# Two-layer network trunk: S5 scan, attention branches, gated merge and MLP

A Trainium2 kernel in Tile, and a series of changes to it. Each change is traced through the code, then its result is given.

For each of two layers the kernel normalises 512 tokens of width 1024, projects them, runs an S5 state-space branch and attention branches, merges these under tanh gates, and applies an MLP with a squared ReLU. Most weights arrive in pieces through the `wr` tiles and are split into F32R high and low parts (`wh`, `wl`), so that TensorE can form near-fp32 products in PSUM banks tagged `mm`; other PSUM banks are tagged `s`, `t`, `y` and `q`. S5 operators are prepared on VectorE and TensorE, written to DRAM tiles such as `kd`, and read back per quarter of the groups in `s5_quarter`. Python generators in `self.bg` interleave this background work with the projections through `tick` and `drain`. Tile dependencies order the engines, slot counts bound each tag, and `self.after` adds scheduling edges behind chosen earlier instructions.

## The inputs

The reference program's inputs, by name, type and shape:

~~~text
x: float32 [1, 512, 1024]
positions: int32 [1, 512]
norm_mix: float32 [2, 1024]
w_in: float32 [2, 1024, 5528]
nsa_cmp_pos: float32 [2, 2, 32, 64]
nsa_cmp_w1: float32 [2, 2, 2048, 128]
nsa_cmp_w2: float32 [2, 2, 128, 64]
swa_sinks: float32 [2, 8]
s5_a_re: float32 [2, 32, 64]
s5_a_im: float32 [2, 32, 64]
s5_log_dt: float32 [2, 32]
s5_b_re: float32 [2, 32, 64, 16]
s5_b_im: float32 [2, 32, 64, 16]
s5_c_re: float32 [2, 32, 16, 64]
s5_c_im: float32 [2, 32, 16, 64]
s5_d: float32 [2, 512]
s5_glu_w: float32 [2, 512, 512]
s5_glu_b: float32 [2, 512]
w_branch_a: float32 [2, 512, 1024]
w_branch_b: float32 [2, 512, 1024]
w_branch_c: float32 [2, 512, 1024]
w_out: float32 [2, 1024, 1024]
norm_mlp: float32 [2, 1024]
w_mlp_up: float32 [2, 1024, 4096]
w_mlp_down: float32 [2, 4096, 1024]
norm_final: float32 [1024]
~~~

## The kernel

This version passes the check below. Parts that the changes do not touch are left out, as marked.

~~~python
import math
from contextlib import ExitStack, contextmanager
import numpy as np
import concourse.bass as bass
import concourse.tile as tile
from concourse import mybir
F32 = mybir.dt.float32
F32R = mybir.dt.float32r
AF = mybir.ActivationFunctionType
OP = mybir.AluOpType
AX = mybir.AxisListType
PSUM = bass.MemoryType.PSUM
DRAM = bass.MemoryType.DRAM
L, S, D = 2, 512, 1024
KT = D // 128
TT = S // 128
NEG = -1e38
STB = 0
NG = 4
ORDER = ("s5_u", None, "project_qb", "project_qa"), ("s5_u", None, "project_qb", "project_qa")
PD = 9, 16, 7
NP = 8
EPS = 1e-6
C_MA = 0
C_MB = 512
C_MC = 768
C_IF = 896
C_E = 928
C_SG = 944
C_NSG = 945
C_HPI = 946
C_N = 948
# ... lines 33 to 50 left out
def bcast_rows(ap1d, n):
    return bass.AP(tensor=ap1d.tensor, offset=ap1d.offset, ap=[[0, 128], [1, n]])
class Trunk:
    def __init__(self, ctx, tc, I, out, layers=L, dbg=None):
# ... lines 55 to 58 left out
        self.cp = ent(tc.tile_pool(name="cp", bufs=1))
        self.wp = ent(tc.tile_pool(name="wp", bufs=3))
        self.hp = ent(tc.tile_pool(name="hp", bufs=1))
        self.dr = ent(tc.tile_pool(name="dr", bufs=1, space=DRAM))
    def dump(self, name, ap):
        if name in self.dbg:
            self.nc.sync.dma_start(self.dbg[name], ap)
    @contextmanager
    def after(self, pins):
        with ExitStack() as s:
            for i in pins:
                s.enter_context(self.tc.issue_after(i.ins))
            yield
    def spawn(self, gen, delay=1):
        item = [delay, gen]
        self.bg.append(item)
        return item
    def advance(self, item):
        try:
            item[0] = next(item[1]) or 1
        except StopIteration:
            self.bg.remove(item)
    def tick(self):
        for item in list(self.bg):
            item[0] -= 1
            if item[0] <= 0:
                self.advance(item)
    def drain(self, *items):
        for item in items or list(self.bg):
            while item in self.bg:
                self.advance(item)
    @contextmanager
    def banks(self, **bufs):
        with self.tc.tile_pool(name="ps", bufs=1, reuse_waits="tile", space=PSUM) as p:
            self.ps, self.nb = p, bufs
            yield
    def bank(self, tag):
        return self.ps.tile([128, 512], F32, name="b_" + tag, tag=tag, bufs=self.nb[tag])
    def raw(self, src, a, b):
        raw = self.wp.tile([128, a, b], F32, name="wr", tag="wr", bufs=2)
        self.nc.sync.dma_start(raw, src)
        return raw
    def piece(self, src, a, b, eng=None):
        if eng == "add":
            return self.split_add(src, self.raw(src, a, b))
        return self.split(self.raw(src, a, b), eng)
    def split_add(self, src, raw):
        nc = self.nc
        hi = self.wp.tile(raw.shape, F32R, name="wh", tag="wh", bufs=3)
        lo = self.wp.tile(raw.shape, F32R, name="wl", tag="wl", bufs=3)
        nc.scalar.activation(lo, raw, AF.Copy, scale=-1.0)
        nc.scalar.copy(hi, raw)
        nc.gpsimd.dma_start(lo, src, accum_op=OP.add)
        return hi, lo
    def split(self, raw, eng=None):
        nc = self.nc
        hi = self.wp.tile(raw.shape, F32R, name="wh", tag="wh", bufs=3)
        lo = self.wp.tile(raw.shape, F32R, name="wl", tag="wl", bufs=3)
        nc.scalar.copy(hi, raw)
        (eng or nc.vector).tensor_tensor(lo, raw, hi.bitcast(F32), op=OP.subtract)
        return hi, lo
    def mm3(self, out, a, b, start, stop):
        (ah, al), (bh, bl) = a, b
# ... lines 122 to 125 left out
    def setup(self):
        nc, I = self.nc, self.I
        self.c = c = self.cp.tile([128, C_N], F32, name="consts")
        self.ident = self.cp.tile([128, 128], F32, name="ident")
# ... lines 130 to 134 left out
        self.mhalf = self.cp.tile([128, 1], F32, name="mhalf")
        nc.vector.memset(self.mhalf, -0.5)
        self.hpi = self.cp.tile([128, 1], F32, name="hpi")
        nc.vector.memset(self.hpi, math.pi / 2)
    def reduce_angle(self, pool, ang, n, name):
        nc = self.nc
        k = pool.tile([128, n], F32, name=name + "_k")
# ... lines 142 to 155 left out
    def rope_tables(self):
        nc, I = self.nc, self.I
        cp = self.cp
        self.rcos = cp.tile([128, TT, 2, 32], F32, name="rcos")
        self.rsin = cp.tile([128, TT, 2, 32], F32, name="rsin")
        with self.tc.tile_pool(name="rt", bufs=1) as p:
            pi = p.tile([128, TT], mybir.dt.int32, name="posi")
            nc.sync.dma_start(pi, I["pos"])
            pf = p.tile([128, TT], F32, name="posf")
            nc.vector.tensor_copy(pf, pi)
            ang = p.tile([128, TT, 32], F32, name="ang")
# ... lines 167 to 170 left out
            cs = p.tile([128, TT, 32], F32, name="rpc")
            sn = p.tile([128, TT, 32], F32, name="rps")
# ... lines 173 to 177 left out
    def norm_begin(self, p, row):
        g = p.tile([128, 2, 512], F32, name="gainb")
        self.nc.sync.dma_start(g, bcast_rows(row, D).rearrange("p (c n) -> p c n", c=2))
        self.npool, self.ngain, self.nstat = p, g, [None] * TT
    def norm_sum(self, t, c, a=0, z=512):
        nc = self.nc
        if c == 0:
            self.nstat[t] = self.cp.tile([128, 7], F32, name="nst", tag="nst", bufs=4)
        st = self.nstat[t]
        junk = self.npool.tile([128, 512], F32, name="nj", tag="nj", bufs=1)
# ... lines 188 to 202 left out
    def norm_half(self, t, c, r, xg=None):
        if xg is None:
            xg = self.npool.tile([128, 512], F32, name="xg", tag="xg", bufs=4)
        self.xg_done = self.nc.vector.scalar_tensor_tensor(xg, self.x[t][:, c * 512:(c + 1) * 512], r, self.ngain[:, c], op0=OP.mult, op1=OP.mult)
        return xg
    def new_h(self):
        self.h = [self.hp.tile([128, KT, S], F32R, name=n, tag=n, bufs=1) for n in ("hh", "hl")]
        return self.h
# ... lines 211 to 214 left out
    def norm_last(self, xg):
        r = self.norm_rstd(TT - 1)
        self.xlast = [self.norm_half(TT - 1, c, r, xg[:, c]) for c in range(2)]
    def last_tile(self, b, mm, xg):
        nc = self.nc
        t = TT - 1
# ... lines 221 to 233 left out
    def y_pool(self):
        self.yp_cm = self.tc.tile_pool(name="yp", bufs=1, side="right", reuse_waits="tile")
        self.yp = self.yp_cm.__enter__()
    def last_turn(self, tag):
        self.pins = [self.norm_turn(TT - 1, c, self.xlast[c], tag) for c in range(2)][1]
# ... lines 239 to 246 left out
    def first_norm(self, pa):
        nc, I, tc = self.nc, self.I, self.tc
        ctx = ExitStack()
        xp, p = (ctx.enter_context(tc.tile_pool(name=n, bufs=1, reuse_waits="tile")) for n in ("xp", "nrm"))
        self.x = [xp.tile([128, D], F32, name=f"x{t}") for t in range(TT)]
# ... lines 252 to 260 left out
        w = p.tile([128, 512], F32R, name="warm")
# ... lines 262 to 266 left out
        def gained(t):
            with self.after(self.pins):
# ... lines 269 to 271 left out
                xg.append([self.norm_half(t, c, r) for c in range(2)])
        def lead(t):
            if t < 2:
                with self.after([self.pow_done]):
# ... lines 276 to 294 left out
    def s5_init(self, l, p):
        nc, I = self.nc, self.I
        V = nc.vector
        Q = nc.gpsimd
        self.r8 = self.cp.tile([128, 32], F32, name="r8", tag="r8", bufs=2)
        def t32(name):
            return p.tile([128, 32], F32, name=name)
        aa = p.tile([128, 2, 32], F32, name="s5a")
# ... lines 303 to 312 left out
        G3 = p.tile([128, 3, 6, 32], F32, name="G3", tag="gx", bufs=1)
        GA, GC, GS = (G3[:, i] for i in range(3))
# ... lines 315 to 321 left out
        PR = p.tile([128, 9, 32], F32, name="PR")
        PI = p.tile([128, 9, 32], F32, name="PI")
        T1, T2 = (p.tile([128, 4, 32], F32, name=n) for n in ("T1", "T2"))
# ... lines 325 to 361 left out
    def s5_prep(self, l, init=None):
# ... lines 363 to 365 left out
        V = nc.vector
        pins = ExitStack()
        with tc.tile_pool(name="prep", bufs=1, side="right", reuse_waits="tile") as p:
            pins.enter_context(self.after(self.pins))
            PR, PI, co_r, co_i, GC, GS, T1, T2, cmul = init[0] if init else list(self.s5_init(l, p))[1]
            PH = p.tile([128, 2, 2, 8, 32], F32, name="PH")
# ... lines 372 to 384 left out
            def load(q):
                bc = p.tile([128, 4, 8, 16], F32, name="bc", bufs=nl)
                LQ.dma_start(bc, I["s5bc"][l, q])
                ed = p.tile([128, 8, 16], F32, name="ed", bufs=nl)
                LQ.dma_start(ed, bcast_rows(I["s5_d"][l, q * 128:(q + 1) * 128], 128).rearrange("p (g h) -> p g h", g=8))
                loaded.append((bc, ed))
            LQ = nc.sync
            ZI = p.tile([128, 8, 144], F32, name="ZI")
            nc.scalar.copy(ZI[:, :, 0:128], self.ident[:, None, :].to_broadcast([128, 8, 128]))
            load(0)
            pins.close()
            yield PD[1]
            for q in range(4):
                pins.enter_context(self.after(self.pins))
                gs = slice(8 * q, 8 * q + 8)
                kd = self.dr.tile([16, 8, 15, 16], F32, name=f"kd{l}{q}")
                win_d = self.dr.tile([128, 8, 128], F32, name=f"win{l}{q}")
                m_d = self.dr.tile([128, 8, 128], F32, name=f"md{l}{q}")
                cs_d = self.dr.tile([128, 2, 8, 64], F32, name=f"cs{l}{q}")
                self.s5d.append((kd, win_d, m_d, cs_d))
                nc.gpsimd.dma_start(kd[:, :, 8:15, :].rearrange("h g a b -> h g (a b)"), self.c[0:16, None, C_MA:C_MA + 112].to_broadcast([16, 8, 112]))
                bc, ed = loaded.pop(0)
                Y1, Y2, Z1, Z2 = (bc[:, i] for i in range(4))
                V.tensor_scalar(Y2, Y2, self.nsg, None, op0=OP.mult)
                V.tensor_scalar(ZI[:, :, 128:144], Z1, self.sg, None, op0=OP.mult)
                sh = [128, 8, 16]
                cr_b = co_r[:, gs, None].to_broadcast(sh)
                ci_b = co_i[:, gs, None].to_broadcast(sh)
                XX = p.tile([128, 576], F32, name="XX", tag="gx", bufs=1)[:, 0:512].rearrange("p (a b g h) -> p a b g h", a=2, b=2, g=8)
                X, TX = XX[:, 0], XX[:, 1]
# ... lines 415 to 421 left out
                def powers(u, e0, name, sign=OP.add):
                    o = p.tile([128, 8, 8, 16], F32, name=name, tag="pw", bufs=2)
                    tm = p.tile([128, 8, 8, 16], F32, name=name + "t", tag="pw", bufs=2)
                    pr, pi = (x[:, e0:e0 + 8, gs].rearrange("p e g -> p g e")[:, :, :, None].to_broadcast(s4) for x in (PR, PI))
                    u1, u2 = (x[:, :, None, :].to_broadcast(s4) for x in u)
                    V.tensor_tensor(o, u1, pr, op=OP.mult)
                    V.tensor_tensor(tm, u2, pi, op=OP.mult)
                    V.tensor_tensor(o, o, tm, op=sign)
                    return o
                wp_ = powers((X[:, 0], X[:, 1]), 1, "wpn")
                E = p.tile([128, 2, 8, 8, 8], F32, name="E", tag="E", bufs=nb)
                Et = p.tile([128, 8, 8, 8], F32, name="Et", bufs=nb)
# ... lines 434 to 449 left out
                wi = p.tile([128, 8, 128], F32, name="wi", bufs=1)
                for g0 in (0, 3, 6):
                    n = min(3, 8 - g0)
                    bk = self.bank("t")
                    for i in range(n):
                        nc.tensor.matmul(bk[:, i * 144:(i + 1) * 144], wp_[:, g0 + i].rearrange("p s h -> p (s h)"), ZI[:, g0 + i], start=True, stop=True)
                    b3 = bk[:, 0:144 * n].rearrange("p (g c) -> p g c", g=n)
                    gn = slice(g0, g0 + n)
                    nc.scalar.copy(wi[:, gn], b3[:, :, 0:128])
                    V.tensor_tensor(ed[:, gn], ed[:, gn], b3[:, :, 128:144], op=OP.add)
                nc.sync.dma_start(bass.AP(tensor=kd.tensor, offset=kd.offset, ap=[[16, 8], [1920, 16], [240, 8], [1, 16]]), ed)
                nc.scalar.dma_start(win_d, wi)
                mo = powers((ZI[:, :, 128:144], Z2), 0, "mo", OP.subtract)
                nc.gpsimd.dma_start(m_d, mo.rearrange("p g s h -> p g (s h)"))
                yield 1
    def proj_tok(self, h, src, n, evac, stride=False, eng=None, lead=None, pre=()):
        nc = self.nc
        hh, hl = h
        part = lambda a, kt, ts: a[kt][:, ts] if isinstance(a, list) else a[:, kt, ts]
        banks = [self.bank("mm") for _ in range(TT)]
        ws = {}
        order = [(kp, t) for kp in range(4) for t in range(TT)]
        if lead:
            order[0:2 * TT] = [(kp, t) for a in (0, 2) for kp in range(2) for t in (a, a + 1)]
        for kp, t in order:
            if lead and kp == 0:
                lead(t)
            if kp < len(pre):
                ws[kp] = pre[kp]
            if kp not in ws:
                with self.after(self.turned[0] if lead and kp < 2 else []):
                    ws[kp] = self.piece(src[kp], 2, n, eng)
            w = ws[kp]
            ts = slice(t, S, TT) if stride else slice(t * 128, (t + 1) * 128)
            for a, b in ((hh, 0), (hl, 0), (hh, 1)):
                for k in range(2):
                    kt = 2 * kp + k
                    nc.tensor.matmul(banks[t][:, 0:n], part(a, kt, ts), w[b][:, k], start=kt == 0 and b == 0 and a is hh, stop=kt == KT - 1 and b == 1)
            self.tick()
        for t in range(TT):
            evac(t, banks[t])
    def resident(self, pool, src, n=4):
        nc = self.nc
        hi, lo = [], []
        for kp in range(n):
            raw = self.wp.tile([128, 2, 512], F32, name="wr", tag="wr", bufs=2)
            nc.sync.dma_start(raw, src[kp])
            for k in range(2):
                h = pool.tile([128, 512], F32R, name="ah", tag="ah", bufs=self.nres)
                o = pool.tile([128, 512], F32R, name="al", tag="al", bufs=self.nres)
# ... lines 500 to 507 left out
    def rope(self, pool, ps, t, out, shape):
        nc = self.nc
        n = int(np.prod(shape))
        a = pool.tile([128, *shape, 2, 32], F32, name="ropa", tag="ropa", bufs=1)
        b = pool.tile([128, *shape, 2, 32], F32, name="ropb", tag="ropb", bufs=1)
# ... lines 513 to 521 left out
    def mixing(self, l, h):
        tc = self.tc
        with ExitStack() as right:
            def pool(name, side="right"):
                return tc.tile_pool(name=name, bufs=1, side=side, reuse_waits="tile")
# ... lines 527 to 530 left out
            z = [yp.tile([128, 4, S], F32R, name=n, tag=t) for n, t in (("zh", "yh"), ("zl", "yl"))]
            with pool("qkv", "left") as self.qkv:
                with pool("pj", "left") as pj, self.banks(mm=4, s=1, t=1, y=2), ExitStack() as left:
                    merged = self.q_pools(right, pool)
                    prep = []
                    if l == 0:
                        pa = pool("pa")
                        *start, init = self.first_norm(pa.__enter__())
                    else:
                        start = [lambda t: t == TT - 1 and self.last_turn("y")]
                    self.project_init(l, pj)
                    if l == 0:
                        prep.append(self.spawn(self.s5_prep(0, init), PD[0]))
                    self.project_kv01(l, h, pj, *start)
                    self.project_kv2(l, h, pj)
                    for f in ORDER[l]:
                        if f is None:
                            if prep:
                                self.drain(*prep)
                                pa.__exit__(None, None, None)
                            s5w = left.enter_context(pool("s5w", "left"))
                            self.spawn(self.s5(l, z, s5w), 5)
                        else:
                            getattr(self, f)(l, h, pj)
                    ng = 0
                    while self.bg and ng < KT:
                        for _ in self.gate_first(l, 2, ng, h, merged):
                            self.tick()
                        ng += 1
                    self.drain()
                    yc = self.glu(l, z, s5w)
                    for ct in range(ng, NG):
                        for _ in self.gate_first(l, 2, ct, h, merged):
                            pass
# ... lines 565 to 568 left out
                yb = [self.ybp.tile([128, 4, S], F32R, name=n, tag=n) for n in ("ybh", "ybl")]
                with pool("att", "left") as p, self.banks(mm=2, s=2, t=2, q=1, y=1):
# ... lines 571 to 573 left out
                    self.dump(f"ya{l}", ya[0].bitcast(F32))
                    for _ in fill:
                        pass
                    for _ in self.merge(l, 0, h, ya, merged, p):
                        pass
            with self.banks(mm=8):
                return self.w_out(l)
    def q_pools(self, right, pool):
        merged = right.enter_context(pool("mp")).tile([128, KT, S], F32, name="merged")
        self.qp = right.enter_context(pool("qp"))
        return merged
    def s5_u(self, l, h, p):
        u = []
        def evac_u(s, b):
            if s == 0:
                self.drain(self.cmp)
                u.append(p.tile([128, 2112], F32, name="u", tag="cu")[:, 0:2048].rearrange("p (g s h) -> p g s h", g=32, s=4))
            self.nc.scalar.copy(u[0][:, :, s, :], b.rearrange("p (g h) -> p g h", g=32))
        self.proj_tok(h, self.I["wu"][l], 512, evac_u, stride=True, eng="add" if l == 0 else None)
        self.u = u[0]
    def s5(self, l, z, p):
        q = [self.s5_quarter(l, i, z, p) for i in range(4)]
        next(q[0])
        yield 2
        next(q[0])
        yield 3
        for i in range(1, 4):
            next(q[i])
            yield 2
            next(q[i - 1])
            yield 3
            next(q[i - 1], None)
            next(q[i])
            yield 3
        yield 3
        next(q[3])
        yield 3
        next(q[3], None)
    def s5_quarter(self, l, q, z, p):
        nc = self.nc
        V = nc.vector
        zh, zl = z
        kd, win_d, m_d, cs_d = self.s5d[q]
        win = p.tile([128, 8, 128], F32, name="win", bufs=1)
        tp = p.tile([128, 8, 128], F32, name="tp", bufs=1)
        cst = p.tile([128, 2, 8, 64], F32, name="cst", bufs=1)
        nc.gpsimd.dma_start(win, win_d)
        nc.gpsimd.dma_start(cst, cs_d)
        win_k = bass.AP(tensor=kd.tensor, offset=kd.offset, ap=[[16, 8], [1920, 16], [240, 8], [1, 128]])
        nc.gpsimd.dma_start(tp, win_k)
        cosT, sinS = cst[:, 0], cst[:, 1]
        U = p.tile([128, 8, 64], F32, name="U", bufs=2)
        b = self.bank("t")
        for i in range(4):
            nc.tensor.transpose(b[:, i * 128:(i + 1) * 128], self.u[:, 8 * q + 2 * i:8 * q + 2 * i + 2], self.ident)
        b5 = b.rearrange("p (i c two) -> p i c two", i=4, two=2)
        for par in range(2):
            for hb in range(2):
                f = nc.scalar.copy
                f(U[64 * hb:64 * hb + 64, par::2, :], b5[64 * par:64 * par + 64, :, :, hb])
        yield
        mt = p.tile([128, 8, 128], F32, name="mt", bufs=1)
        nc.gpsimd.dma_start(mt, m_d)
        b1 = self.bank("s")
        for g in range(8):
            nc.tensor.matmul(b1[:, g * 64:(g + 1) * 64], win[:, g], U[:, g], start=True, stop=True)
        bo = [self.bank("y") for _ in range(2)]
        for g in range(8):
            nc.tensor.matmul(bo[g // 4][0:64, (g % 4) * 128:(g % 4 + 1) * 128], U[:, g], tp[:, g], start=g % 4 == 0, stop=False, skip_group_check=True)
        A, B, G = (p.tile([128, 8, 64], F32, name="s" + n, tag="sw", bufs=4) for n in ("A", "B", "G"))
        b13 = b1.rearrange("p (g c) -> p g c", g=8)
        for k in (0, 64):
            nc.scalar.copy(B[k:k + 64], b13[64 - k:128 - k])
        V.tensor_tensor(A, b13, cosT, op=OP.mult)
        V.tensor_tensor(B, B, sinS, op=OP.mult)
        V.tensor_tensor(A, A, B, op=OP.add)
        for g in range(8):
            r = self.r8[:, 8 * q + g:8 * q + g + 1].to_broadcast([128, 64])
            V.tensor_tensor_scan(G[:, g], r, A[:, g], initial=0.0, op0=OP.mult, op1=OP.add)
        nc.gpsimd.memset(A[:, :, 0:1], 0.0)
        for k in (0, 64):
            V.tensor_tensor(B[k:k + 64, :, 0:63], G[64 - k:128 - k, :, 0:63], sinS[64 - k:128 - k, :, 0:63], op=OP.mult)
        V.tensor_tensor(A[:, :, 1:64], G[:, :, 0:63], cosT[:, :, 0:63], op=OP.mult)
        V.tensor_tensor(A[:, :, 1:64], A[:, :, 1:64], B[:, :, 0:63], op=OP.add)
        yield
        y2 = p.tile([64, 8, 8, 16], F32, name="y2", bufs=1)
        for k in range(2):
            for g in range(4):
                nc.tensor.matmul(bo[k][0:64, g * 128:(g + 1) * 128], A[:, 4 * k + g], mt[:, 4 * k + g], start=False, stop=g == 3, skip_group_check=True)
            nc.scalar.copy(y2[:, :, 4 * k:4 * k + 4, :], bo[k][0:64].rearrange("p (g s h) -> p s g h", g=4, s=8))
        yield
        bz = self.bank("t")
        for s in range(8):
            nc.tensor.transpose(bz[:, s * 64:(s + 1) * 64], y2[:, s].rearrange("p g h -> p (g h)"), self.ident[0:64, 0:64])
        t1 = p.tile([128, S], F32, name="gt1", tag="gt", bufs=2)
        nc.scalar.activation(t1, bz, AF.Gelu_apprx_tanh)
        nc.scalar.copy(zh[:, q], t1)
        self.z_done = V.tensor_tensor(zl[:, q], t1, zh[:, q].bitcast(F32), op=OP.subtract)
    def glu(self, l, z, p):
        nc, I = self.nc, self.I
        V = nc.vector
        zh, zl = z
        gb = p.tile([128, 4], F32, name="gb")
# ... lines 677 to 687 left out
        for ct in range(4):
            t1 = p.tile([128, S], F32, name="gl1", tag="gt", bufs=2)
            t2 = p.tile([128, S], F32, name="gl2", tag="gt", bufs=2)
# ... lines 691 to 693 left out
            src = t2.rearrange("p (j c) -> p c j", j=8)[:, :, ::-1]
            oh = zh[:, ct].rearrange("p (c j) -> p c j", j=8)
            ol = zl[:, ct].rearrange("p (c j) -> p c j", j=8)
            nc.scalar.activation(oh, src, AF.Copy, scale=0.5)
            V.scalar_tensor_tensor(ol, src, 0.5, oh.bitcast(F32), op0=OP.mult, op1=OP.subtract)
        return zh, zl
    def fill(self, l, h, yc, yb, merged, p, ng):
        for ct in range(ng, KT):
            yield from self.gate_first(l, 2, ct, h, merged, "add")
        yield from self.merge(l, 2, h, yc, merged, p, True, eng="add")
        while not self.b_done:
            yield 0
        yield from self.merge(l, 1, h, yb, merged, p, eng="add")
    def gate(self, l, br, ct, h, eng):
        w = self.piece(self.I["wg"][l, br, ct], 8, 128, eng)
        b = self.bank("mm")
        for kt in range(KT):
            self.mm3(b, (w[0][:, kt], w[1][:, kt]), (h[0][:, kt], h[1][:, kt]), kt == 0, kt == KT - 1)
            if kt % 2:
                yield 1.28
        return b
    def gate_first(self, l, br, ct, h, merged, eng=None):
        b = yield from self.gate(l, br, ct, h, eng)
        self.nc.scalar.activation(merged[:, ct], b, AF.Tanh, scale=0.5)
    def merge(self, l, br, h, y, merged, pool, first=False, eng=None):
        nc, I = self.nc, self.I
        for cp_ in range(4):
            w2 = self.piece(I["wp"][l, br, cp_], 8, 128, eng)
            for ci in range(2):
                ct = 2 * cp_ + ci
                if not first:
                    t = pool.tile([128, S], F32, name="mgt", tag="mgt", bufs=2)
                    b = yield from self.gate(l, br, ct, h, eng)
                    nc.scalar.activation(t, b, AF.Tanh, scale=0.5)
                bp = self.bank("mm")
                for kt in range(4):
                    self.mm3(bp, (w2[0][:, 4 * ci + kt], w2[1][:, 4 * ci + kt]), (y[0][:, kt], y[1][:, kt]), kt == 0, kt == 3)
                    if kt % 2:
                        yield 1.28
                if first:
                    nc.vector.scalar_tensor_tensor(merged[:, ct], merged[:, ct], 1.0, bp, op0=OP.add, op1=OP.mult)
                else:
                    nc.vector.scalar_tensor_tensor(t, t, 1.0, bp, op0=OP.add, op1=OP.mult)
                    nc.vector.tensor_tensor(merged[:, ct], merged[:, ct], t, op=OP.add)
                if br == 0:
                    mh = self.qp.tile([128, S], F32R, name=f"mh{ct}", tag="q", bufs=8)
                    if ct % 4 == 0:
                        ml4 = self.ybp.tile([128, 4, S], F32R, name=f"ml{ct}", tag=("ybh", "ybl")[ct // 4])
                    ml = ml4[:, ct % 4]
                    nc.scalar.activation(mh, merged[:, ct], AF.Copy, scale=0.5)
                    nc.vector.scalar_tensor_tensor(ml, merged[:, ct], 0.5, mh.bitcast(F32), op0=OP.mult, op1=OP.subtract)
                    self.m[0].append(mh)
                    self.m[1].append(ml)
    def attend_out(self, pool, bank, y, hts, t):
        nc = self.nc
        tmp = pool.tile([64, 4, 128], F32, name="avt", tag="avt", bufs=1)
        y32 = pool.tile([128, 2, 128], F32, name="avy", tag="avy", bufs=2)
# ... lines 751 to 758 left out
    def q_stack(self, pool, q4):
        nc = self.nc
        qd = pool.tile([128, 4, 2, 64], F32, name="qd", tag="qd", bufs=2)
# ... lines 762 to 765 left out
        qh = pool.tile([128, 4, 128], F32R, name="qh", tag="qh", bufs=2)
        ql = pool.tile([128, 4, 128], F32R, name="ql", tag="ql", bufs=2)
# ... lines 768 to 775 left out
    def p_parts(self, pool, blocks, rows=None):
# ... lines 777 to 780 left out
        ph = pool.tile([128, 512], F32R, name="pth", tag="pth", bufs=2)
# ... lines 782 to 785 left out
        pl = pool.tile([128, 512], F32R, name="ptl", tag="ptl", bufs=2)
        nc.vector.tensor_tensor(pl, b, ph.bitcast(F32), op=OP.subtract)
        return ph, pl
    def evac_q(self, pool, name):
        q = [None] * TT
        setattr(self, name, q)
        def f(t, b):
            q[t] = self.qp.tile([128, 8, 64], F32, name=f"{name}{t}", tag="q", bufs=8)
            self.rope(pool, b.rearrange("p (h d) -> p h d", h=8), t, q[t], [8])
        return f
    def project_init(self, l, p):
        qkv = self.qkv
        self.v = [None] + [qkv.tile([128, 2, TT, 128], F32R, name=f"v{b}") for b in (1, 2)]
        self.kc1 = qkv.tile([128, 2, 32 + S], F32R, name="kst1")
        self.kcst = self.kc1[:, :, 0:32]
        self.k = [None, self.kc1[:, :, 32:], qkv.tile([128, 2, S], F32R, name="kst2")]
        self.vb = qkv.tile([128, TT, 128], F32R, name="vb")
        self.kb = qkv.tile([128, 1, S], F32R, name="kstb")
        self.gates = qkv.tile([128, TT, 24], F32, name="gates")
        ck = p.tile([128, 2, 2 * S + 32], F32, name="ck", tag="cu")
        self.ck = [ck[:, j] for j in range(2)]
        self.pos = p.tile([128, 2, 16], F32, name="cpos", tag="cpos", bufs=1)
        for j in range(2):
            self.nc.gpsimd.dma_start(self.pos[:, j], self.I["cpos"][l, j])
# ... lines 810 to 814 left out
    def k_parts(self, k, b, t, n=2):
        o = [k[:, h, t * 128:(t + 1) * 128] for h in range(n)]
        r = [slice(64 * h, 64 * h + 64) for h in range(2)]
        for h in range(n):
            self.nc.scalar.copy(o[h][r[h]], b[r[h]])
        for h in range(n):
            self.nc.vector.tensor_tensor(o[h][r[1 - h]], b[r[h]], o[h][r[h]].bitcast(F32), op=OP.subtract)
    def project_kv2(self, l, h, p):
        nc = self.nc
        kds = []
        def evac(t, b):
            kv = b[:, 0:256].rearrange("p (j h d) -> p j h d", j=2, h=2)
            kd = p.tile([128, 4, 64], F32, name="kd", tag="kd", bufs=4)
            self.rope(p, kv[:, 0], t, kd[:, 0:2], [2])
            self.rope(p, b[:, 280:344].rearrange("p (h d) -> p h d", h=1), t, kd[:, 2:3], [1])
            self.v_split(self.v[2][:, :, t, :], kv[:, 1])
            self.v_split(self.vb[:, t:t + 1, :], b[:, 344:408].rearrange("p (h d) -> p h d", h=1))
            g = self.gates[:, t]
            nc.scalar.activation(g, b[:, 256:280], AF.Tanh, scale=0.5)
            nc.vector.tensor_scalar(g, g, 0.5, 0.5, op0=OP.mult, op1=OP.add)
            kds.append(kd)
        def turn():
            for t in range(TT):
                b2, bb = self.pairs_T(kds[t][:, 0:2], kds[t][:, 2:3])
                self.k_parts(self.k[2], b2, t)
                self.k_parts(self.kb, bb, t, 1)
                yield 1
        self.proj_tok(h, self.I["wkv2"][l], 408, evac, eng="add" if l == 0 else None)
        self.spawn(turn(), 6)
    def project_kv01(self, l, h, p, lead=None, pre=()):
        nc = self.nc
        ck = [c[:, 0:2 * S].rearrange("p (h t) -> p h t", h=2) for c in self.ck]
        kds = []
        def for_blocks(c, b, t):
            f = 1 if t == 0 else 0
            for h in range(2):
                r = slice(64 * h, 64 * h + 64)
                nc.scalar.copy(c[0:64, h, t * 128:(t + 1) * 128], b[r])
                nc.scalar.copy(c[64:128, h, t * 128 - 1 + f:t * 128 + 127], b[r, f:])
        def evac(t, b):
            kv = b.rearrange("p (r j h d) -> p r j h d", r=2, j=2, h=2)
            kd = p.tile([128, 4, 64], F32, name="kd", tag="kd", bufs=4)
            self.rope(p, kv[:, :, 0], t, kd, [2, 2])
            self.v_split(self.v[1][:, :, t, :], kv[:, 1, 1])
            v0 = p.tile([128, 2, 64], F32, name="v0", tag="v0", bufs=4)
            nc.scalar.copy(v0, kv[:, 0, 1])
            kds.append((kd, v0))
        def turn():
            for t in range(TT):
                kd, v0 = kds[t]
                bk, b1, bv = self.pairs_T(kd[:, 0:2], kd[:, 2:4], v0)
                for_blocks(ck[0], bk, t)
                self.k_parts(self.k[1], b1, t)
                for_blocks(ck[1], bv, t)
                yield 1
            yield from self.compress(l, p)
        self.proj_tok(h, self.I["wkv01"][l], 512, evac, eng="add" if l == 0 else None, lead=lead, pre=pre)
        self.cmp = self.spawn(turn(), 2)
    def project_qb(self, l, h, p):
        self.proj_tok(h, self.I["wqb"][l], 512, self.evac_q(p, "qb"), eng="add" if l == 0 else None)
    def project_qa(self, l, h, p):
        self.proj_tok(h, self.I["wqa"][l], 512, self.evac_q(p, "qa"))
    def compress(self, l, p):
        nc, I, ck = self.nc, self.I, self.ck
        V = nc.vector
        self.vcst = self.qkv.tile([128, 2, 128], F32R, name="vcst")
        with self.after(self.pins):
            for j in range(2):
                V.tensor_copy(ck[j][:, 2 * S::2], self.pos[:, j])
        for j in range(2):
            bh = self.bank("y")
            w1s = []
            def load(w):
                w1 = p.tile([128, 4, 128], F32, name="cw1", tag="cw1", bufs=2)
                nc.sync.dma_start(w1, I["cw1"][l, j, w])
                w1s.append(w1)
            load(0)
            for w in range(4):
                if w < 3:
                    load(w + 1)
                yield 2
                w1 = w1s[w]
                for i in range(4):
                    ii = 4 * w + i
                    nc.tensor.matmul(bh[:, 0:65], w1[:, i], ck[j][:, 2 * ii:2 * ii + 1025:16], start=ii == 0, stop=ii == 15)
            pb = p.tile([128, 1], F32, name="cpb", tag="cpb", bufs=2)
            nc.scalar.copy(pb, bh[:, 64:65])
            hid = p.tile([128, 2, 32], F32, name="chid", tag="chid", bufs=1)
            V.memset(hid, 0.0)
            nc.scalar.activation(hid[:, :, 0:31], bh[:, 0:64].rearrange("p (a n) -> p a n", a=2)[:, :, 0:31], AF.Gelu_apprx_tanh, bias=pb)
            w2 = p.tile([128, 2, 64], F32, name="cw2", tag="cw2", bufs=1)
            for d2 in range(2):
                nc.sync.dma_start(w2[:, d2], I["cw2"][l, j])
            yield 2
            bo = self.bank("y")
            if j == 0:
                nc.tensor.matmul(bo[:, 0:64], w2.rearrange("p a d -> p (a d)"), hid.rearrange("p a n -> p (a n)"), start=True, stop=True)
                bo3 = bo[:, 0:64].rearrange("p (a n) -> p a n", a=2)
                nc.scalar.copy(self.kcst, bo3)
                V.tensor_tensor(self.kcst[64:128], bo3[64:128], self.kcst[64:128].bitcast(F32), op=OP.subtract)
            else:
                hd = p.tile([128, 2, 4, 32], F32, name="chd", tag="chd", bufs=1)
                V.tensor_copy(hd, hid[:, :, None, :].to_broadcast([128, 2, 4, 32]))
                for kvh in range(2):
                    nc.tensor.matmul(bo[:, kvh * 64:kvh * 64 + 64], hd[:, kvh].rearrange("p r n -> p (r n)"), w2[:, 0], start=True, stop=True)
                bo3 = bo[:, 0:128].rearrange("p (a d) -> p a d", a=2)
                V.memset(self.vcst[:, :, 64:128].bitcast(F32), 0.0)
                nc.scalar.copy(self.vcst[:, :, 0:64], bo3)
                for r in (32, 96):
                    o = self.vcst[r:r + 32, :, 0:64]
                    V.tensor_tensor(o, bo3[r:r + 32], o.bitcast(F32), op=OP.subtract)
    def b_parts(self, l, p, yb, t, hg):
        nc = self.nc
        V = nc.vector
        nk = 1 if t == 0 else 2
        P = []
        def scores():
            q = self.q_stack(p, self.qb[t][:, 4 * hg:4 * hg + 4])
            yield 0.6, 0.43
            m = p.tile([128, 4, 4], F32, name="bm", tag="bm", bufs=3)
            mx, nm, den, es = (m[:, i] for i in range(4))
            sk = self.sk[:, 4 * hg:4 * hg + 4]
            for i2 in range(2):
                b = self.bank("s")
                Pt = p.tile([128, 2, 256], F32, name="bP", tag="P", bufs=NP)
# ... lines 940 to 974 left out
    def av(self, by, todo, last):
        mm = self.nc.tensor.matmul
        while len(todo) > (0 if last else 1):
            v, ph, pl = todo.pop(0)
            first = not self.started
            self.started = True
            end = last and not todo
            mm(by, v, ph, start=first, stop=end and pl is None)
            if pl is not None:
                mm(by, v, pl, start=False, stop=end)
            yield 0, 0.43
        if last:
            self.started = False
    def a_parts(self, l, p, ya, t, kvh, br):
        nc = self.nc
        V = nc.vector
        nk = t + 1
        P = []
# ... lines 993 to 1012 left out
        def compressed():
# ... lines 1014 to 1024 left out
            Pd = p.tile([128, 4, 4, 32], F32, name="aPd", tag="aPd", bufs=1)
            nc.scalar.copy(Pd, Pc[:, :, None, :].to_broadcast([128, 4, 4, 32]))
            u["Pd"] = Pd
        def scores():
            if br == 1:
                u["q"] = self.q_stack(p, self.qa[t][:, 4 * kvh:4 * kvh + 4])
                yield 0.6, 0.43
                m = p.tile([128, 3, 3, 4], F32, name="am", tag="am", bufs=2)
                u["mx"], u["nm"], u["den"] = (m[:, i] for i in range(3))
                u["g"] = self.gates[:, t].rearrange("p (b k i) -> p b k i", b=3, k=2)[:, :, kvh]
                u["Pc"] = p.tile([128, 4, 32], F32, name="aPc", tag="aPc", bufs=2)
# ... lines 1036 to 1039 left out
            for i in range(4):
# ... lines 1041 to 1050 left out
                Pt = p.tile([128, S], F32, name="aP", tag="P", bufs=NP)
# ... lines 1052 to 1086 left out
    def attention(self, l, p, yb, yp, fill):
        nc = self.nc
        self.sk = p.tile([128, 8], F32, name="sk")
# ... lines 1090 to 1106 left out
        def units():
# ... lines 1108 to 1110 left out
            for t in range(TT):
                for kvh in range(2):
                    for br in (1, 2):
                        if ya[0] is None:
                            ya[:] = [yp.tile([128, 4, S], F32R, name=n, tag=tg) for n, tg in (("yah", "yh"), ("yal", "yl"))]
                        sc, pr = self.a_parts(l, p, ya, t, kvh, br)
                        yield True, sc(), pr()
        prev, self.b_done, was_a = iter(()), False, False
        for is_a, sc, pr in units():
            self.b_done = was_a
            a = b = True
            while a or b:
                a = a and step(sc)
                b = b and step(prev)
            prev, was_a = pr, is_a
        while step(prev):
            pass
        return ya
    def w_out(self, l):
        nc, I = self.nc, self.I
        self.xp = self.tc.tile_pool(name="xp", bufs=1, reuse_waits="tile")
        xp = self.xp.__enter__()
        self.x = [xp.tile([128, D], F32, name=f"x{t}") for t in range(TT)]
        for t in range(TT):
            src = I["x"][t * 128:(t + 1) * 128] if l == 0 else self.xd[t]
            nc.sync.dma_start(self.x[t], src)
        with self.tc.tile_pool(name="mhl", bufs=1, reuse_waits="tile") as p:
            self.norm_begin(p, I["norm_mlp"][l])
            mh, ml = self.m
            def evac(t, b):
                self.add_x(t, 0, b)
                self.norm_sum(t, 0)
            self.proj_tok(self.m, I["wo"][l, 0], 512, evac)
            self.nres = 8
            wh, wl = self.resident(p, I["wo"][l, 1])
            h = self.new_h()
            for t in range(TT):
                b = self.bank("mm")
                ts = slice(t * 128, (t + 1) * 128)
                def mm(o, a, z):
                    for kt in range(KT):
                        self.mm3(o, (mh[kt][:, ts], ml[kt][:, ts]), (wh[kt][:, a:z], wl[kt][:, a:z]), kt == 0, kt == KT - 1)
                mm(b, 0, 512)
                if t:
                    self.norm_T(t - 1)
                self.add_x(t, 1, b)
                self.norm_sum(t, 1)
            self.norm_last(xp.tile([128, 2, 512], F32, name="xgl"))
        self.dump(f"xm{l}", self.x[0])
        return h
    def mlp(self, l, h):
        nc, I, tc = self.nc, self.I, self.tc
        last = l == self.layers - 1
        with tc.tile_pool(name="mlp", bufs=1, reuse_waits="tile") as p, self.banks(mm=7, t=1):
            prep = iter(()) if last else self.s5_prep(l + 1)
            steps = ((0, 2), (0, 5), (1, 1), (1, 3), (1, 6), (2, 1), (2, 3), (2, 6), (3, 1), (3, 3))
            later = []
            for fc in range(4):
                act = []
                for f in range(8):
                    if (fc, f) in steps:
                        next(prep, None)
                    if not later:
                        two = (f, f + 1) if (fc, f) == (0, 0) else (f,)
                        parts = [(self.piece(I["wup"][l, fc * 8 + g], 8, 128, None), self.bank("mm")) for g in two]
                        for a, z in ((0, S - 128), (S - 128, S)) if len(two) > 1 else ((0, S),):
                            for w, b in parts:
                                for kt in range(KT):
                                    if z < S and b is parts[1][1] and kt == 3:
                                        self.last_turn("t")
                                    self.mm3(b[:, a:z], (w[0][:, kt], w[1][:, kt]), (h[0][:, kt, a:z], h[1][:, kt, a:z]), kt == 0, kt == KT - 1)
                        later = [b for w, b in parts]
                    b = later.pop(0)
                    r = p.tile([128, S], F32, name="rel", tag="rel", bufs=3)
                    ah = p.tile([128, S], F32R, name="ah", tag="ah", bufs=16)
                    al = p.tile([128, S], F32R, name="al", tag="al", bufs=16)
                    nc.scalar.activation(r, b, AF.Relu)
                    nc.vector.tensor_tensor(r, b, r, op=OP.mult)
                    self.pins = (nc.scalar.copy(ah, r), nc.vector.tensor_tensor(al, r, ah.bitcast(F32), op=OP.subtract))
                    act.append((ah, al))
                for cc in range(2):
                    if fc == 3 and cc == 1:
                        break
                    banks = [self.bank("mm") for _ in range(TT)]
                    for kp in range(4):
                        w = self.piece(I["wdn"][l, fc, cc, kp], 2, 512, None)
                        for t in range(TT):
                            for k in range(2):
                                f = 2 * kp + k
                                ts = slice(t * 128, (t + 1) * 128)
                                self.mm3(banks[t], (act[f][0][:, ts], act[f][1][:, ts]), (w[0][:, k], w[1][:, k]), f == 0, f == 7)
                    if fc == 3:
                        nrm = self.tc.tile_pool(name="nrm", bufs=1, reuse_waits="tile")
# ... lines 1204 to 1211 left out
            if not last:
                h = self.new_h()
                self.xd = [self.dr.tile([128, D], F32, name=f"xd{t}") for t in range(TT)]
            for t in range(TT):
                b = self.bank("mm")
                ts = slice(t * 128, (t + 1) * 128)
                def mm(o, a, z):
                    for f in range(8):
                        self.mm3(o, (act[f][0][:, ts], act[f][1][:, ts]), (wh[f][:, a:z], wl[f][:, a:z]), f == 0, f == 7)
                if last and t == TT - 1:
                    self.last_tile(b, mm, nrm_p.tile([128, 2, 512], F32, name="xgl"))
# ... lines 1223 to 1235 left out
            if not last:
                self.y_pool()
                self.norm_last(self.yp.tile([128, 4, S], F32, name="xgl", tag="yh"))
# ... lines 1239 to 1281 left out
def kernel(**inputs):
# ... lines 1283 to 1286 left out
    for name, a in layout(inputs).items():
        arrays["in_" + name] = a
        I[name] = nc.dram_tensor("in_" + name, a.shape, mybir.dt.from_np(a.dtype), kind="ExternalInput").ap()
    out = nc.dram_tensor("out_0_dram", (1, S, D), F32, kind="ExternalOutput").ap()
# ... lines 1291 to 1296 left out
~~~

## The check

Each version is built for the chip and then run in the instruction-level simulator with its race detector on. The run must end, and the outputs must be finite and agree with the reference within bounds. A version can fail by a data race (a PSUM bank conflict among them), a semaphore race, a deadlock, NaN or inf, wrong values, a read of memory that it has not written, or a refusal by the build. The simulator fills memory that was never written with NaN and refuses most reads of bytes that still belong to an earlier tile. Tile gives a tile its slot at its first write; tiles of one tag take their slots in the order in which the code first writes them, while other ready work may be reordered; a deadlock over slots is found when the kernel is built.

## Change 1, to the kernel above

~~~diff
--- before.py
+++ after.py
@@ -99,9 +99,9 @@
         self.nc.sync.dma_start(raw, src)
         return raw
     def piece(self, src, a, b, eng=None):
-        if eng == "add":
+        if eng == "add" or eng == "fill" and self.early:
             return self.split_add(src, self.raw(src, a, b))
-        return self.split(self.raw(src, a, b), eng)
+        return self.split(self.raw(src, a, b), None if eng == "fill" else eng)
     def split_add(self, src, raw):
         nc = self.nc
         hi = self.wp.tile(raw.shape, F32R, name="wh", tag="wh", bufs=3)
@@ -397,12 +397,12 @@
             for q in range(4):
                 pins.enter_context(self.after(self.pins))
                 gs = slice(8 * q, 8 * q + 8)
-                kd = self.dr.tile([16, 8, 15, 16], F32, name=f"kd{l}{q}")
+                kd = self.dr.tile([16, 15, 8, 16], F32, name=f"kd{l}{q}")
                 win_d = self.dr.tile([128, 8, 128], F32, name=f"win{l}{q}")
                 m_d = self.dr.tile([128, 8, 128], F32, name=f"md{l}{q}")
                 cs_d = self.dr.tile([128, 2, 8, 64], F32, name=f"cs{l}{q}")
                 self.s5d.append((kd, win_d, m_d, cs_d))
-                nc.gpsimd.dma_start(kd[:, :, 8:15, :].rearrange("h g a b -> h g (a b)"), self.c[0:16, None, C_MA:C_MA + 112].to_broadcast([16, 8, 112]))
+                nc.gpsimd.dma_start(kd[:, 8:15].rearrange("h a g b -> h a (g b)"), self.c[0:16, None, C_MA:C_MA + 128].to_broadcast([16, 7, 128]))
                 bc, ed = loaded.pop(0)
                 Y1, Y2, Z1, Z2 = (bc[:, i] for i in range(4))
                 V.tensor_scalar(Y2, Y2, self.nsg, None, op0=OP.mult)
@@ -457,7 +457,7 @@
                     gn = slice(g0, g0 + n)
                     nc.scalar.copy(wi[:, gn], b3[:, :, 0:128])
                     V.tensor_tensor(ed[:, gn], ed[:, gn], b3[:, :, 128:144], op=OP.add)
-                nc.sync.dma_start(bass.AP(tensor=kd.tensor, offset=kd.offset, ap=[[16, 8], [1920, 16], [240, 8], [1, 16]]), ed)
+                nc.sync.dma_start(bass.AP(tensor=kd.tensor, offset=kd.offset, ap=[[128, 8], [1920, 16], [1, 128]]), ed.rearrange("p g h -> p (g h)"))
                 nc.scalar.dma_start(win_d, wi)
                 mo = powers((ZI[:, :, 128:144], Z2), 0, "mo", OP.subtract)
                 nc.gpsimd.dma_start(m_d, mo.rearrange("p g s h -> p g (s h)"))
@@ -478,7 +478,7 @@
                 ws[kp] = pre[kp]
             if kp not in ws:
                 with self.after(self.turned[0] if lead and kp < 2 else []):
-                    ws[kp] = self.piece(src[kp], 2, n, eng)
+                    ws[kp] = self.piece(src[kp], 2, n, None if lead else eng)
             w = ws[kp]
             ts = slice(t, S, TT) if stride else slice(t * 128, (t + 1) * 128)
             for a, b in ((hh, 0), (hl, 0), (hh, 1)):
@@ -541,9 +541,14 @@
                     self.project_init(l, pj)
                     if l == 0:
                         prep.append(self.spawn(self.s5_prep(0, init), PD[0]))
+                    ng = 0
                     self.project_kv01(l, h, pj, *start)
+                    if l == 0:
+                        ng = self.early_gates(l, ng, 1, h, merged)
                     self.project_kv2(l, h, pj)
                     for f in ORDER[l]:
+                        if l == 0 and f:
+                            ng = self.early_gates(l, ng, 1, h, merged)
                         if f is None:
                             if prep:
                                 self.drain(*prep)
@@ -552,7 +557,6 @@
                             self.spawn(self.s5(l, z, s5w), 5)
                         else:
                             getattr(self, f)(l, h, pj)
-                    ng = 0
                     while self.bg and ng < KT:
                         for _ in self.gate_first(l, 2, ng, h, merged):
                             self.tick()
@@ -578,6 +582,11 @@
                         pass
             with self.banks(mm=8):
                 return self.w_out(l)
+    def early_gates(self, l, ng, n, h, merged):
+        for ct in range(ng, ng + n):
+            for _ in self.gate_first(l, 2, ct, h, merged, "add"):
+                self.tick()
+        return ng + n
     def q_pools(self, right, pool):
         merged = right.enter_context(pool("mp")).tile([128, KT, S], F32, name="merged")
         self.qp = right.enter_context(pool("qp"))
@@ -615,7 +624,7 @@
         zh, zl = z
         kd, win_d, m_d, cs_d = self.s5d[q]
         win = p.tile([128, 8, 128], F32, name="win", bufs=1)
-        tp = p.tile([128, 8, 128], F32, name="tp", bufs=1)
+        tp = p.tile([128, 8, 8, 16], F32, name="tp", bufs=1)
         cst = p.tile([128, 2, 8, 64], F32, name="cst", bufs=1)
         nc.gpsimd.dma_start(win, win_d)
         nc.gpsimd.dma_start(cst, cs_d)
~~~

It reorders `kd` to position-before-group, gives `tp` a fourth dimension, adds `early_gates` in layer 0, and takes `split_add` away from the leading projection. Two things are to be checked: whether `win_k` and `tp[:, g]` in `s5_quarter` fetch the elements that the new `kd` writes put there, and whether `early_gates` and later loops fill each `merged[:, ct]` exactly once without a slot deadlock.

The new `ed` store puts position a, group g, channel b of row h at offset 1920h + 128a + 16g + b for a = 0..7, and the pre-fill covers a = 8..14. `win_k` is untouched: `ap=[[16, 8], [1920, 16], [240, 8], [1, 128]]` reads partition (i, h), slot g, from 1920h + 16i + 240g + 0..127. The highest offset in a row is 112 + 1680 + 127 = 1919, so every read lands on written bytes.

They are the wrong elements. `tp[:, g]` is 128 consecutive elements of a partition. For i = 0, g = 0 these are offsets 0..127, now position 0 of groups 0 to 7, while the product with `U[:, 0]` needs positions 0 to 7 of group 0. For g = 1 they start at 240 = 128 + 112, position 1 of group 7. `bo` mixes groups, and `y2` carries that into `z`.

Layer 0 calls `early_gates` four times, so `ng` is 4; the `while` loop continues there and `range(ng, NG)` is empty. Each gate takes an `mm` bank after `proj_tok` has evacuated its four. The fault is the S5 operator alone.

Verdict: it gives wrong values.

Result: the version gave wrong values.

~~~text
output 0 (1, 512, 1024): relative error 5.446e-01 (under 2e-2 is asked for); farthest at (0, 411, 219): -10.460830688476562 for 11.88514232635498
~~~

## Change 2, to the kernel above

~~~diff
--- before.py
+++ after.py
@@ -99,17 +99,7 @@
         self.nc.sync.dma_start(raw, src)
         return raw
     def piece(self, src, a, b, eng=None):
-        if eng == "add":
-            return self.split_add(src, self.raw(src, a, b))
         return self.split(self.raw(src, a, b), eng)
-    def split_add(self, src, raw):
-        nc = self.nc
-        hi = self.wp.tile(raw.shape, F32R, name="wh", tag="wh", bufs=3)
-        lo = self.wp.tile(raw.shape, F32R, name="wl", tag="wl", bufs=3)
-        nc.scalar.activation(lo, raw, AF.Copy, scale=-1.0)
-        nc.scalar.copy(hi, raw)
-        nc.gpsimd.dma_start(lo, src, accum_op=OP.add)
-        return hi, lo
     def split(self, raw, eng=None):
         nc = self.nc
         hi = self.wp.tile(raw.shape, F32R, name="wh", tag="wh", bufs=3)
@@ -589,7 +579,7 @@
                 self.drain(self.cmp)
                 u.append(p.tile([128, 2112], F32, name="u", tag="cu")[:, 0:2048].rearrange("p (g s h) -> p g s h", g=32, s=4))
             self.nc.scalar.copy(u[0][:, :, s, :], b.rearrange("p (g h) -> p g h", g=32))
-        self.proj_tok(h, self.I["wu"][l], 512, evac_u, stride=True, eng="add" if l == 0 else None)
+        self.proj_tok(h, self.I["wu"][l], 512, evac_u, stride=True, eng=None)
         self.u = u[0]
     def s5(self, l, z, p):
         q = [self.s5_quarter(l, i, z, p) for i in range(4)]
@@ -699,11 +689,11 @@
         return zh, zl
     def fill(self, l, h, yc, yb, merged, p, ng):
         for ct in range(ng, KT):
-            yield from self.gate_first(l, 2, ct, h, merged, "add")
-        yield from self.merge(l, 2, h, yc, merged, p, True, eng="add")
+            yield from self.gate_first(l, 2, ct, h, merged, None)
+        yield from self.merge(l, 2, h, yc, merged, p, True, eng=None)
         while not self.b_done:
             yield 0
-        yield from self.merge(l, 1, h, yb, merged, p, eng="add")
+        yield from self.merge(l, 1, h, yb, merged, p, eng=None)
     def gate(self, l, br, ct, h, eng):
         w = self.piece(self.I["wg"][l, br, ct], 8, 128, eng)
         b = self.bank("mm")
@@ -734,7 +724,7 @@
                     nc.vector.scalar_tensor_tensor(merged[:, ct], merged[:, ct], 1.0, bp, op0=OP.add, op1=OP.mult)
                 else:
                     nc.vector.scalar_tensor_tensor(t, t, 1.0, bp, op0=OP.add, op1=OP.mult)
-                    nc.vector.tensor_tensor(merged[:, ct], merged[:, ct], t, op=OP.add)
+                    (eng or nc.vector).tensor_tensor(merged[:, ct], merged[:, ct], t, op=OP.add)
                 if br == 0:
                     mh = self.qp.tile([128, S], F32R, name=f"mh{ct}", tag="q", bufs=8)
                     if ct % 4 == 0:
@@ -839,7 +829,7 @@
                 self.k_parts(self.k[2], b2, t)
                 self.k_parts(self.kb, bb, t, 1)
                 yield 1
-        self.proj_tok(h, self.I["wkv2"][l], 408, evac, eng="add" if l == 0 else None)
+        self.proj_tok(h, self.I["wkv2"][l], 408, evac, eng=None)
         self.spawn(turn(), 6)
     def project_kv01(self, l, h, p, lead=None, pre=()):
         nc = self.nc
@@ -868,10 +858,10 @@
                 for_blocks(ck[1], bv, t)
                 yield 1
             yield from self.compress(l, p)
-        self.proj_tok(h, self.I["wkv01"][l], 512, evac, eng="add" if l == 0 else None, lead=lead, pre=pre)
+        self.proj_tok(h, self.I["wkv01"][l], 512, evac, eng=None, lead=lead, pre=pre)
         self.cmp = self.spawn(turn(), 2)
     def project_qb(self, l, h, p):
-        self.proj_tok(h, self.I["wqb"][l], 512, self.evac_q(p, "qb"), eng="add" if l == 0 else None)
+        self.proj_tok(h, self.I["wqb"][l], 512, self.evac_q(p, "qb"))
     def project_qa(self, l, h, p):
         self.proj_tok(h, self.I["wqa"][l], 512, self.evac_q(p, "qa"))
     def compress(self, l, p):
@@ -979,7 +969,7 @@
             first = not self.started
             self.started = True
             end = last and not todo
-            mm(by, v, ph, start=first, stop=end and pl is None)
+            mm(by, v[0:64], ph[0:64], start=first, stop=False); mm(by, v[64:128], ph[64:128], start=False, stop=end and pl is None)
             if pl is not None:
                 mm(by, v, pl, start=False, stop=end)
             yield 0, 0.43
~~~

It removes `split_add` so that every weight piece goes through `split`, lets `merge` choose its adding engine, and divides the first matmul in `av` into two 64-partition halves. Two things are to be checked: whether `v` and `ph` hold valid data on all 128 partitions for every `todo` entry, and whether the start and stop flags make both halves accumulate into one sum in `by`.

The two halves `v[0:64]`, `ph[0:64]` and `v[64:128]`, `ph[64:128]` together name exactly the 128 rows of the line they replace. `ph` is a `[128, 512]` tile, so no row is read that was not read already. With no `"add"` left, `eng or nc.vector` is VectorE in `merge` and in every `split` that `piece` calls.

The flags ask for one sum: `start=first` stands on the first half only, the second has `start=False`, and `stop` comes with the last matmul. The operands, however, have 64 rows starting at partitions 0 and 64, so the instructions are two row tiles of the array. Each writes 128 partitions by 512 fp32 columns of `by`, which is the same whole bank in all four quadrants. Both stand in TensorE's own queue with no semaphore wait between them.

The Trainium skill's TensorE page says that matmuls on distinct row groups run concurrently, starting a few nanoseconds apart, so queue order does not separate their writes. Its PSUM page says that row tiles may not access one bank and quadrant together, and that software must order them. The first entry `av` pops makes two unordered writes to `by`.

Verdict: it fails with a data race.

Result: the version failed with a data race.

~~~text
PsumBankConflict: PSUM bank conflict (core 0): PE WRITE(b_y_2253) and the earlier PE WRITE(b_y_2253) both use PSUM bank 3, partitions 0-31, and nothing orders them: the earlier instruction is PE instruction #953 and engine PE is only synchronized with PE instructions through #947. PSUM collision: two Tensor Engine matmuls from different row tiles (stationary operands at SBUF partitions 0 and 64, tiling mode 64x128) write the same PSUM bank quadrant (partitions 0-127 and 0-127) without ordering. The PE array runs different row tiles of one tiling mode concurrently; on trn2 this is NRT error 1004 (PSUM_COLLISION) at 4 or more fp32 columns per matmul and silently wrong sums at 1-2 columns. Order the two with a semaphore wait, or put them on different banks. (neuron-cc's scheduler fences such pairs, in a pass concourse does not run; Tile serializes the accesses to each PSUM bank.)
[cut]
~~~

## Change 3, to the kernel above

~~~diff
--- before.py
+++ after.py
@@ -99,17 +99,7 @@
         self.nc.sync.dma_start(raw, src)
         return raw
     def piece(self, src, a, b, eng=None):
-        if eng == "add":
-            return self.split_add(src, self.raw(src, a, b))
         return self.split(self.raw(src, a, b), eng)
-    def split_add(self, src, raw):
-        nc = self.nc
-        hi = self.wp.tile(raw.shape, F32R, name="wh", tag="wh", bufs=3)
-        lo = self.wp.tile(raw.shape, F32R, name="wl", tag="wl", bufs=3)
-        nc.scalar.activation(lo, raw, AF.Copy, scale=-1.0)
-        nc.scalar.copy(hi, raw)
-        nc.gpsimd.dma_start(lo, src, accum_op=OP.add)
-        return hi, lo
     def split(self, raw, eng=None):
         nc = self.nc
         hi = self.wp.tile(raw.shape, F32R, name="wh", tag="wh", bufs=3)
@@ -589,7 +579,7 @@
                 self.drain(self.cmp)
                 u.append(p.tile([128, 2112], F32, name="u", tag="cu")[:, 0:2048].rearrange("p (g s h) -> p g s h", g=32, s=4))
             self.nc.scalar.copy(u[0][:, :, s, :], b.rearrange("p (g h) -> p g h", g=32))
-        self.proj_tok(h, self.I["wu"][l], 512, evac_u, stride=True, eng="add" if l == 0 else None)
+        self.proj_tok(h, self.I["wu"][l], 512, evac_u, stride=True, eng=None)
         self.u = u[0]
     def s5(self, l, z, p):
         q = [self.s5_quarter(l, i, z, p) for i in range(4)]
@@ -699,11 +689,11 @@
         return zh, zl
     def fill(self, l, h, yc, yb, merged, p, ng):
         for ct in range(ng, KT):
-            yield from self.gate_first(l, 2, ct, h, merged, "add")
-        yield from self.merge(l, 2, h, yc, merged, p, True, eng="add")
+            yield from self.gate_first(l, 2, ct, h, merged, None)
+        yield from self.merge(l, 2, h, yc, merged, p, True, eng=None)
         while not self.b_done:
             yield 0
-        yield from self.merge(l, 1, h, yb, merged, p, eng="add")
+        yield from self.merge(l, 1, h, yb, merged, p, eng=None)
     def gate(self, l, br, ct, h, eng):
         w = self.piece(self.I["wg"][l, br, ct], 8, 128, eng)
         b = self.bank("mm")
@@ -734,7 +724,7 @@
                     nc.vector.scalar_tensor_tensor(merged[:, ct], merged[:, ct], 1.0, bp, op0=OP.add, op1=OP.mult)
                 else:
                     nc.vector.scalar_tensor_tensor(t, t, 1.0, bp, op0=OP.add, op1=OP.mult)
-                    nc.vector.tensor_tensor(merged[:, ct], merged[:, ct], t, op=OP.add)
+                    (eng or nc.vector).tensor_tensor(merged[:, ct], merged[:, ct], t, op=OP.add)
                 if br == 0:
                     mh = self.qp.tile([128, S], F32R, name=f"mh{ct}", tag="q", bufs=8)
                     if ct % 4 == 0:
@@ -839,7 +829,7 @@
                 self.k_parts(self.k[2], b2, t)
                 self.k_parts(self.kb, bb, t, 1)
                 yield 1
-        self.proj_tok(h, self.I["wkv2"][l], 408, evac, eng="add" if l == 0 else None)
+        self.proj_tok(h, self.I["wkv2"][l], 408, evac, eng=None)
         self.spawn(turn(), 6)
     def project_kv01(self, l, h, p, lead=None, pre=()):
         nc = self.nc
@@ -868,10 +858,10 @@
                 for_blocks(ck[1], bv, t)
                 yield 1
             yield from self.compress(l, p)
-        self.proj_tok(h, self.I["wkv01"][l], 512, evac, eng="add" if l == 0 else None, lead=lead, pre=pre)
+        self.proj_tok(h, self.I["wkv01"][l], 512, evac, eng=None, lead=lead, pre=pre)
         self.cmp = self.spawn(turn(), 2)
     def project_qb(self, l, h, p):
-        self.proj_tok(h, self.I["wqb"][l], 512, self.evac_q(p, "qb"), eng="add" if l == 0 else None)
+        self.proj_tok(h, self.I["wqb"][l], 512, self.evac_q(p, "qb"))
     def project_qa(self, l, h, p):
         self.proj_tok(h, self.I["wqa"][l], 512, self.evac_q(p, "qa"))
     def compress(self, l, p):
~~~

It removes `split_add`, has `piece` send every weight piece through `split` with its VectorE subtraction, and lets `merge` take its adding engine from `eng`. Two things are to be checked: whether every `eng` reaching `split` or `merge` is None or an engine, and whether the subtractions, layer 1's under `self.after(self.turned[0])` among them, leave the `wr`, `wh` and `wl` slots free of a cyclic wait.

`s5_u`, `project_kv2` and `project_kv01` now pass `eng=None`, `project_qb` passes nothing, and `fill` gives None to `gate_first` and to both `merge` calls. `mixing` calls `gate_first` and `merge(l, 0, ...)` with the default, and `mlp` passes None to `piece`. So `eng or nc.vector` is `nc.vector` in every printed call, and no string is asked for `tensor_tensor`. `lo` is `raw` minus `hi`, ordered after `nc.scalar.copy(hi, raw)` because it reads `hi`.

`issue_after` needs instructions that exist when the block opens, so a piece waits under `self.turned[0]` only for work earlier in the code. With `lead`, kp 0 and 1 run for t = 0 and 1, then for t = 2 and 3, and kp 2 and 3 follow. Two pieces are live then, against three `wh` and three `wl` slots.

A `wr` slot is released by the copy and the subtraction that read it. These wait for a `wh` and a `wl` slot, and so at most for matmuls of the piece three earlier in the code. Piece 3 can take the slots of piece 0, whose last matmul at (0, 3) precedes every kp 2 matmul. All these waits point backwards, so no circle closes.

Verdict: it passes the check.

Result: the version passed the check.

## Change 4, on top of change 3

~~~diff
--- before.py
+++ after.py
@@ -99,7 +99,17 @@
         self.nc.sync.dma_start(raw, src)
         return raw
     def piece(self, src, a, b, eng=None):
-        return self.split(self.raw(src, a, b), eng)
+        if eng == "add" or eng == "fill" and self.early:
+            return self.split_add(src, self.raw(src, a, b))
+        return self.split(self.raw(src, a, b), None if eng == "fill" else eng)
+    def split_add(self, src, raw):
+        nc = self.nc
+        hi = self.wp.tile(raw.shape, F32R, name="wh", tag="wh", bufs=3)
+        lo = self.wp.tile(raw.shape, F32R, name="wl", tag="wl", bufs=3)
+        nc.scalar.activation(lo, raw, AF.Copy, scale=-1.0)
+        nc.scalar.copy(hi, raw)
+        nc.gpsimd.dma_start(lo, src, accum_op=OP.add)
+        return hi, lo
     def split(self, raw, eng=None):
         nc = self.nc
         hi = self.wp.tile(raw.shape, F32R, name="wh", tag="wh", bufs=3)
@@ -387,12 +397,12 @@
             for q in range(4):
                 pins.enter_context(self.after(self.pins))
                 gs = slice(8 * q, 8 * q + 8)
-                kd = self.dr.tile([16, 8, 15, 16], F32, name=f"kd{l}{q}")
+                kd = self.dr.tile([16, 15, 8, 16], F32, name=f"kd{l}{q}")
                 win_d = self.dr.tile([128, 8, 128], F32, name=f"win{l}{q}")
                 m_d = self.dr.tile([128, 8, 128], F32, name=f"md{l}{q}")
                 cs_d = self.dr.tile([128, 2, 8, 64], F32, name=f"cs{l}{q}")
                 self.s5d.append((kd, win_d, m_d, cs_d))
-                nc.gpsimd.dma_start(kd[:, :, 8:15, :].rearrange("h g a b -> h g (a b)"), self.c[0:16, None, C_MA:C_MA + 112].to_broadcast([16, 8, 112]))
+                nc.gpsimd.dma_start(kd[:, 8:15].rearrange("h a g b -> h a (g b)"), self.c[0:16, None, C_MA:C_MA + 128].to_broadcast([16, 7, 128]))
                 bc, ed = loaded.pop(0)
                 Y1, Y2, Z1, Z2 = (bc[:, i] for i in range(4))
                 V.tensor_scalar(Y2, Y2, self.nsg, None, op0=OP.mult)
@@ -969,7 +979,7 @@
             first = not self.started
             self.started = True
             end = last and not todo
-            mm(by, v, ph, start=first, stop=end and pl is None)
+            mm(by, v[0:64], ph[0:64], start=first, stop=False); mm(by, v[64:128], ph[64:128], start=False, stop=end and pl is None)
             if pl is not None:
                 mm(by, v, pl, start=False, stop=end)
             yield 0, 0.43
~~~

It restores `split_add` as an option of `piece`, declares and pre-fills `kd` with position before group, and divides the first matmul in `av` into two 64-partition halves. Two things are to be checked: whether the pre-fill and the `ed` store together give `win_k` the right value at every `kd` element it reads, and whether both halves in `av` accumulate into one sum in `by`.

Each row h of `kd` has 1920 elements. The pre-fill `kd[:, 8:15]` on the new shape `[16, 15, 8, 16]` covers offsets 8 × 128 = 1024 to 1919. The `ed` store keeps `ap=[[16, 8], [1920, 16], [240, 8], [1, 16]]`, so for each g it writes 240g to 240g + 127. Below 1024 that leaves 128..239, 368..479, 608..719 and 848..959 written by nobody.

`win_k` keeps the old strides as well, reading 16i + 240g + 0..127. At i = 0 it stays inside what `ed` wrote. At i = 1, g = 0 it reads 16..143, and its last 16 elements, 128..143, were never written. Each larger i takes 16 more, and the same holds for g = 1, 2 and 3. The load of `tp` from `kd` in the first step of quarter 0 therefore fetches NaN.

In `av` the flags ask for one sum, but the halves are row tiles at partitions 0 and 64 writing one bank unordered, a second fault. It is met later: `mixing` drains `s5` before it opens the banks for `attention`.

Verdict: it produces NaN or inf.

Result: the version produced NaN or inf.

~~~text
NonfiniteError: kd00_752 has 28672 nan elements, 21.875%
~~~
